# A change to a kernel

A Trainium2 kernel in raw Bass. Each change is traced through the code before it is run; then its result is given, and at the end why.

## The inputs

From the reference program:

~~~python
D_MODEL = 2048
BATCH = 1
SEQ = 256
DEPTH = 1
POOL_WINDOWS = (2, 4, 8, 16)
POOL_GROUPS = 4
POOL_GROUP_DIM = D_MODEL // 16
POOL_WIDTH = POOL_GROUPS * POOL_GROUP_DIM
GDN_HEAD_DIM = 128
GDN_HEADS = (3 * D_MODEL // 8) // GDN_HEAD_DIM
GDN_WIDTH = GDN_HEADS * GDN_HEAD_DIM
GDN_CONV = 4
GDN_CHUNK = 64
LRU_BLOCK_DIM = 128
LRU_WIDTH = D_MODEL - POOL_WIDTH - GDN_WIDTH
LRU_BLOCKS = LRU_WIDTH // LRU_BLOCK_DIM
LRU_CONV = 4
LRU_C = 8.0
IN_SIZES = (POOL_WIDTH, GDN_WIDTH, GDN_WIDTH, GDN_WIDTH, GDN_WIDTH, GDN_HEADS, GDN_HEADS, LRU_WIDTH, LRU_WIDTH)
IN_COLS = POOL_WIDTH + 4 * GDN_WIDTH + 2 * GDN_HEADS + 2 * LRU_WIDTH
D_FF = 3 * D_MODEL
FFN_CONV = 3
EPS = 1e-6
DEPTH_2 = 2
CHUNK = 64
Q_BLOCK = 128
N_BRANCH = 3
BRANCH_WIDTH = D_MODEL // 2
A_NOPE = 128
A_ROPE = 64
A_V = 128
A_HEADS = BRANCH_WIDTH // A_V
A_Q_RANK = D_MODEL // 4
A_KV_RANK = D_MODEL // 8
A_ROPE_THETA = 10000.0
B_DK = 64
B_DV = 128
B_HEADS = BRANCH_WIDTH // B_DV
B_ROT = B_DK // 4
def setup_inputs(seed=0):
    out = dict(first_inputs(seed))
    for name, value in second_inputs(seed + 1).items():
        if name != "x":
            out[name + "_2"] = value
    return out
def setup_inputs(seed=0):
    import zlib
    import numpy as np
    out = dict(_drawn_inputs(seed))
    spreads = {}
    factors = {'norm1_w': 3.225,
     'pool_b': 8.0,
     'gdn_norm_w': 5.776,
     'lru_conv_b': 2.809,
     'lru_ba': 8.0,
     'lru_bx': 8.0,
     'norm2_w': 3.378,
     'g_pre_2': 4.1,
     'a_g_cq_2': 8.0,
     'a_g_ckv_2': 8.0,
     'a_g_q_2': 8.0,
     'a_g_k_2': 8.0,
     'b_g_q_2': 8.0,
     'b_g_k_2': 8.0,
     'b_g_sub_2': 8.0,
     'c_g_q_2': 8.0,
     'c_g_k_2': 8.0,
     'c_rel_bias_2': 4.687}
    for name, (base, spread) in spreads.items():
        noise = np.random.default_rng([zlib.crc32(name.encode()), seed]).standard_normal(out[name].shape)
        drawn = base * np.exp(spread * noise) if base else spread * noise
        out[name] = jnp.asarray(drawn.astype(out[name].dtype))
    for name, factor in factors.items():
        out[name] = (out[name] * factor).astype(out[name].dtype)
    return out
~~~

## The kernel

This version passes the check below. Parts that the changes do not touch are left out, as marked.

~~~python
from contextlib import ExitStack
import concourse.bass as bass
import numpy as np
from concourse import mybir
F32 = mybir.dt.float32
F32R = mybir.dt.float32r
ALU = mybir.AluOpType
ACT = mybir.ActivationFunctionType
LN_EXP = "natural_log_exp_and_others"
P = 128
SEQ = 256
D = 2048
KT = D // P
DFF = 3 * D
EPS = 1e-6
UNIT = KT * P
# ... lines 17 to 21 left out
LB = 6
LRU_C = 8.0
MIX_POOL, MIX_GDN, MIX_LRU = 0, 4, 10
# ... lines 25 to 29 left out
B_GDN, B_POOL, B_LRU, B_WOUT, B_FFN = 0, 6, 7, 10, 14
FFN_BODIES = 12
# ... lines 32 to 80 left out
        S = Semaphores(nc)
# ... lines 82 to 84 left out
        def at_least(eng, name, value):
            if isinstance(value, int) and value <= 0:
                return
            eng.wait_ge(S[name], value)
# ... lines 89 to 96 left out
        ident, ones, ones64 = shared[:, 0:P], shared[:, P:2 * P], shared[:, 2 * P:3 * P]
        eps = sb("eps", 1)
# ... lines 99 to 101 left out
        bank = [ctx.enter_context(nc.psum_tensor(f"bank{i}", [P, 512], F32)) for i in range(2)]
        m = [ctx.enter_context(nc.psum_tensor(f"m{i}", [P, 512], F32)) for i in range(6)]
        def load_unit(sp, n, b, src, cols=UNIT):
# ... lines 105 to 111 left out
        def split_hi(act, n, b, cols=UNIT):
            at_least(act, f"raw_full{b}", 16 * n + 16)
            at_least(act, "unit_done", 4 * n + b - 1)
            for c in parts(cols):
                act.activation(w_hi[:, b % 2, c], raw[:, b, c], ACT.Copy).then_inc(S["hi_done"], 1)
        def split_lo_part(dve, n, b, k, cols=UNIT):
            c = parts(cols)[k]
            dve.wait_ge(S["hi_done"], 8 * n + 2 * b + k + 1)
            dve.tensor_tensor(w_lo[:, b % 2, c], raw[:, b, c], w_hi[:, b % 2, c].bitcast(F32),
                              ALU.subtract).then_inc(S["lo_done"], 1)
        def split_lo(dve, n, b, cols=UNIT):
            for k in range(2):
                split_lo_part(dve, n, b, k, cols)
        def unit(pe, n, b, act_of, outs, ready=None):
            total = sum(g[2] for g in outs)
            pe.wait_ge(S["lo_done"], 8 * n + 2 * b + 1)
            for o, t0, nt, start, stop in outs:
                for k in range(t0, t0 + nt):
                    if k == first_tiles(total):
                        pe.wait_ge(S["lo_done"], 8 * n + 2 * b + 2)
                    if ready is not None:
                        ready(k)
                    a_hi, a_lo = act_of(k)
                    c = slice(k * P, (k + 1) * P)
                    pe.matmul(o, w_hi[:, b % 2, c], a_hi, start=start and k == t0, stop=False)
                    pe.matmul(o, w_hi[:, b % 2, c], a_lo, start=False, stop=False)
                    last = pe.matmul(o, w_lo[:, b % 2, c], a_hi, start=False, stop=stop and k == t0 + nt - 1)
            last.then_inc(S["unit_done"], 1)
        def unit_tiles(pe, n, b, act_of, o, k0, k1):
            for k in range(k0, k1):
                if k in (0, first_tiles(KT)):
                    pe.wait_ge(S["lo_done"], 8 * n + 2 * b + (1 if k == 0 else 2))
                a_hi, a_lo = act_of(k)
                c = slice(k * P, (k + 1) * P)
                pe.matmul(o, w_hi[:, b % 2, c], a_hi, start=k == 0, stop=False)
                pe.matmul(o, w_hi[:, b % 2, c], a_lo, start=False, stop=False)
                last = pe.matmul(o, w_lo[:, b % 2, c], a_hi, start=False, stop=k == KT - 1)
            if k1 == KT:
                last.then_inc(S["unit_done"], 1)
        def of(buf, base=0):
            return lambda k: (buf[:, base + k, 0:SEQ], buf[:, base + k, SEQ:2 * SEQ])
# ... lines 153 to 160 left out
        def scaled(dve, dst, src):
            return dve.tensor_tensor(dst, src[:, 0:SEQ], rn[:, :], ALU.mult)
# ... lines 163 to 167 left out
        def add_squares(pool, j, width=SEQ):
# ... lines 169 to 183 left out
        def sum_squares(pe, j, width=SEQ):
# ... lines 185 to 195 left out
        def normed(pe, ns):
            return lambda k: pe.wait_ge(S["h_lo"], KT * ns + k + 1)
# ... lines 198 to 200 left out
def first_block(nc, t, ctx, S, g):
    sb, at_least = g["sb"], g["at_least"]
    load_unit, split_hi, split_lo, split_lo_part, unit, unit_tiles, of = (
        g[k] for k in ("load_unit", "split_hi", "split_lo", "split_lo_part", "unit", "unit_tiles", "of"))
    x, h, ident, ones, eps = (g[k] for k in ("x", "h", "ident", "ones", "eps"))
    bank, m, shared, mixed = g["bank"], g["m"], g["shared"], g["mixed"]
    gained_hi, gained_lo, scaled, normed, square_tile, add_squares, sum_squares, factor_act = (
        g[k] for k in ("gained_hi", "gained_lo", "scaled", "normed", "square_tile", "add_squares", "sum_squares",
                       "factor_act"))
    rn, tn, sqx = g["rn"], g["tn"], g["sqx"]
    with ExitStack() as scope:
# ... lines 212 to 216 left out
        v1 = buf("v1", V1_COLS)
        def vec(name, k=None, n=1):
            a, cols = V1[name]
            return v1[:, a:a + cols] if k is None else v1[:, bass.ds(a + k, n)]
# ... lines 221 to 245 left out
        oy, zs = buf("oy", SEQ), buf("zs", SEQ)
# ... lines 247 to 258 left out
        pd, py = sig, pre
# ... lines 260 to 322 left out
        def _(act):
# ... lines 324 to 392 left out
            def mix(j, side):
# ... lines 394 to 404 left out
                for k, (src, col) in enumerate(((0, egd), (0, bexpg), (2, beta))):
                    for p in range(2):
                        act.activation(kcols[:, 2 * k + p, :], m[1][:, (src + p) * P:(src + p + 1) * P], ACT.Copy,
                                       scale=col[:, p, bass.ds(j, 1)]).then_inc(S["kcols"], 1)
# ... lines 409 to 448 left out
            def gates(i):
                act.preload_act_table_set(LN_EXP)
                for s in range(2):
                    act.wait_ge(S["gate_mm"], 2 * i + s + 1)
                    for k in range(2):
                        act.activation(lg[:, s, k, :], m[s][:, k * SEQ:(k + 1) * SEQ], ACT.Exp, scale=-1.0,
                                       bias=neg_b[:, bass.ds(k * LB + 2 * i + s, 1)]).then_inc(S["lru_ge"], 1)
# ... lines 456 to 471 left out
            def blocks(i, mix):
                n = B_LRU + i
                for s in range(2):
# ... lines 475 to 481 left out
                    act.activation(conv_of[i][:, s, :], lru_in[s], ACT.Identity, bias=vec("lru_cb", blk),
                                   scale=vec("lru_conv", blk * 4 + 3)).then_inc(S["ltap0"], 1)
# ... lines 484 to 503 left out
            def way_out(i):
                for b in range(4):
                    split_hi(act, B_WOUT + i + (b + 1) // 4, (b + 1) % 4)
                    act.wait_ge(S[f"x_add{b % 2}"], 2 * i + b // 2 + 1)
                    square_tile(act, 0, 4 * i + b, b)
                    gained_hi(act, 1, 4 * i + b, vec("norm2", 4 * i + b))
# ... lines 510 to 514 left out
            def ffn_third(third, last):
                n0 = B_FFN + third * FFN_BODIES
                with act.Fori(0, 8) as i:
                    n = n0 + i
                    for s in range(2):
# ... lines 520 to 523 left out
                        act.activation(fg[:, s, :], pre[:, s, :], ACT.Copy,
                                       scale=vec("ffn_conv", 3 * pair + 2)).then_inc(S["ftap0"], 1)
# ... lines 526 to 547 left out
        def _(dve):
# ... lines 549 to 623 left out
            def window_sum(b):
                w = POOL_WINDOWS[b]
                dve.wait_ge(S["pool_u"], b + 1)
                src, at, k = pu[:, :], 1, 0
                while at < w:
# ... lines 629 to 633 left out
                    src, at, k = dst, 2 * at, k + 1
# ... lines 635 to 820 left out
            def recur(i):
# ... lines 822 to 829 left out
                two = bass.ds(MIX_LRU + 2 * i, 2)
# ... lines 831 to 878 left out
            def ffn_third(third, last):
                n0 = B_FFN + third * FFN_BODIES
# ... lines 881 to 923 left out
        def _(pe):
            def tr(out_, in_):
                return pe.transpose(out_, in_, ident)
            def free(i, b):
                at_least(pe, "u_done", 4 * i + b - 1)
# ... lines 929 to 933 left out
            def filler(n, free, first=0):
                at = [8 * first]
# ... lines 936 to 1090 left out
            def way_out(n, i, added, third=None):
                for b in range(4):
                    at_least(pe, f"x_add{b % 2}", added + 2 * i + b // 2)
                    if third is not None and b < 2:
                        up_done(third, b)
                    unit(pe, n, b, of(mixed), [(bank[b % 2][:, 0:SEQ], 0, KT, True, True)],
                         products(third) if third is not None and b == 0 else None)
# ... lines 1098 to 1105 left out
            def ffn_third(third, last):
                n0 = B_FFN + third * FFN_BODIES
# ... lines 1108 to 1133 left out
                with pe.Fori(1, 4) as i:
                    down(i, False)
            with pe.Fori(0, THIRDS - 1) as third:
                ffn_third(third, False)
            ffn_third(THIRDS - 1, True)
L_PRE, L_A, L_B, L_C, L_OUT, L_BODIES = 0, 2, 6, 22, 46, 50
L_COMB = (14, 30, 38)
F_PRE, F_A, F_COMB_A, F_B, F_COMB_B, F_C, F_COMB_C, F_OUT, F_ALL = 0, 6, 14, 30, 62, 78, 110, 126, 142
# ... lines 1142 to 1147 stand in the diff
V2_AT = KT
OUT_PARTS = ((0, 4), (4, 8), (8, 12), (12, 14), (14, 15), (15, 16))
def layer_constants():
# ... lines 1151 to 1157 left out
    def table(dim, theta, period):
# ... lines 1159 to 1161 left out
        cos, sin = np.ones((P, SEQ), f), np.zeros((P, SEQ), f)
# ... lines 1163 to 1168 left out
    mask = np.concatenate([np.where(np.arange(P)[None] // GC <= q, 0.0, NEG),
                           np.where(np.arange(SEQ)[None] // GC <= q + 2, 0.0, NEG)], 1).astype(np.float32)
# ... lines 1171 to 1177 stand in the diff
        g[k] for k in ("gained_hi", "gained_lo", "scaled", "normed", "square_tile", "add_squares", "sum_squares",
                       "factor_act"))
    with ExitStack() as scope:
# ... lines 1181 to 1195 left out
        p_t = buf("p_t", 3 * P)
        v_tok = buf("v_tok", [2, SEQ])
        zs = buf("zs2", [2, SEQ])
        bias_t = buf("bias_t", 3 * P)
        stat = buf("stat", [4, 4])
# ... lines 1201 to 1205 left out
        oy = buf("oy2", SEQ)
        lat_rs = sgy[:, 0:3, :]
        r1 = kr[:, :]
        def vec(l, name, n=None):
            a, cols = V2[name]
            return v2[:, bass.ds(l * V2_COLS + V2_AT + a, n or cols)]
# ... lines 1212 to 1220 left out
        def head_no(l, br, hd):
            return l * 3 * NH + br * NH + hd
        def v_no(l, br, i):
            return l * (2 * NH + NH // 2) + (0, NH // 2, NH // 2 + NH)[br] + i
# ... lines 1225 to 1228 left out
        def walk(eng, l, pair_body, head_body, comb_body, latents, pair_hooks, pair_tail, head_hooks, head_tail):
# ... lines 1230 to 1232 left out
            def later_pair(i):
                def hooks(k):
                    pair_tail(l, i - 2, k)
                    pair_hooks(l, i - 1, k)
                return hooks
            with eng.Fori(2, pairs) as i:
# ... lines 1239 to 1246 stand in the diff
                    head_hooks(l, br, i - 1, k)
                    head_tail(l, br, i - 2, k)
                return hooks
            def last_head(br, i):
                def hooks(k):
                    if k % 2 == 0:
                        step = 2 * (i % 2) + k // 2
                        if i < 2:
                            later_head(br, NH)(step)
                        else:
                            head_tail(l, br, NH - 1, step)
# ... lines 1258 to 1280 left out
        def _(sp):
# ... lines 1282 to 1312 left out
            for i, (a, b) in enumerate(OUT_PARTS):
                sp.wait_ge(S["bank0"], last + (b + 1) // 2)
                sp.wait_ge(S["bank1"], last + b // 2)
                sp.dma_start(out[:, a:b, :], x[:, a:b, :]).then_inc(S["out"], 16)
            sp.wait_ge(S["raw_full0"], 16 * (N_FIRST + NL * L_BODIES + 1))
            sp.wait_ge(S["out"], 16 * len(OUT_PARTS))
        @block.gpsimd
        def _(pool):
# ... lines 1321 to 1323 left out
            for k in range(KT):
                pool.tensor_tensor(x[:, k, :], x[:, k, :], r1, ALU.mult).then_inc(S["final_r"], 1)
# ... lines 1326 to 1331 stand in the diff
                    pool.tensor_tensor(zs[:, e, :], pre[:, 7 + e, :], sig[:, e, :], ALU.mult).then_inc(S["z_silu"], 1)
                with pool.Fori(0, NH // 2) as i:
                    for e in range(2):
                        T = head_no(l, BR_A, 2 * i + e)
                        gated(T, e, T if e == 0 else T - 1)
                with pool.Fori(0, NH) as i:
                    gated(head_no(l, BR_B, i), 0, head_no(l, BR_B, i))
                with pool.Fori(0, NH) as i:
                    pool.wait_ge(S["max0"], 2 * head_no(l, BR_C, i))
                    pool.dma_start(bias_t[:, :], t["bias"][l * NH + i, :, :]).then_inc(S["bias_in"], 16)
                    pool.wait_ge(S["bias_in"], 16 * (l * NH + i) + 16)
                    pool.tensor_tensor(bias_t[:, :], bias_t[:, :], mask, ALU.add).then_inc(S["bias_ok"], 1)
# ... lines 1344 to 1347 left out
        def _(act):
# ... lines 1349 to 1366 left out
            def norm(br, T, B=None):
# ... lines 1368 to 1371 left out
                act.activation(rs, m[0][:, :].rearrange("p (k s) -> p k s", k=2), ACT.Ln, bias=eps[:, 0:1],
                               scale=1.0 / (64 if br == BR_B else P)).then_inc(S["h_ln"], 1)
# ... lines 1374 to 1424 left out
            def head_hooks(l, br, j, k):
                T, B = head_no(l, br, j), b_no(l, j)
                if k == 0:
                    norm(br, T, B)
                elif k == 1:
                    z_sigmoid(T, 0)
                elif k == 2:
                    v_copy(T, v_no(l, br, j), m[0][:, 0:SEQ], v_tok[:, 0, :])
                    exponentials(br, T, B)
# ... lines 1434 to 1481 left out
            def comb_body(l, br, i, hooks, split_y=False):
                n = base(l) + L_COMB[br] + i
                for b in range(4):
                    split_hi(act, n + (b + 1) // 4, (b + 1) % 4, (HALF, UNIT)[b % 2])
                    hooks(b)
                    if b % 2 == 0:
                        act.wait_ge(S["bank0"], 2 * (n - N_FIRST) + b // 2 + 1)
                        act.activation(sg[:, b // 2, :], sg[:, b // 2, :], ACT.Sigmoid).then_inc(S["gate_sig"], 1)
                if split_y:
                    act.wait_ge(S["y_done"], l * 2 * KT + KT + 2 * i + 2)
                    act.activation(mid[:, bass.ds(2 * i + 8, 2), 0:SEQ], y[:, bass.ds(2 * i, 2), :], ACT.Copy).then_inc(S["y_hi"], 1)
# ... lines 1493 to 1501 stand in the diff
                        act.wait_ge(S["lam_ss"], l + 1)
# ... lines 1503 to 1531 stand in the diff
        def _(dve):
# ... lines 1533 to 1539 left out
            def z_one(T, e):
                dve.wait_ge(S["z_e"], T + 1)
                dve.tensor_scalar(sig[:, e, :], sig[:, e, :], 1e18, 1.0, ALU.min, ALU.add).then_inc(S["z_1p"], 1)
# ... lines 1543 to 1577 left out
            def divide(br, T, B):
# ... lines 1579 to 1582 left out
                dve.reciprocal(stat[:, 2, 0:nstat], stat[:, 1, 0:nstat]).then_inc(S["recip"], 1)
                dve.wait_ge(S["recip"], T + 1)
                if br == BR_B:
                    dve.tensor_scalar(stat[:, 2, 2:4], stat[:, 2, 2:4], lam[:, 4:5], None, ALU.mult).then_inc(S["b_lam"], 1)
                    dve.wait_ge(S["b_lam"], B + 1)
                for k, (a, b) in enumerate(((0, P), (P, 3 * P))):
                    dve.tensor_scalar(sc[:, 0, a:b], sc[:, 0, a:b], stat[:, 2, k:k + 1], None, ALU.mult).then_inc(S["p_norm"], 1)
                if br == BR_B:
                    dve.wait_ge(S["p_norm"], 2 * T + 2)
                    for k, (a, b) in enumerate(((0, P), (P, 3 * P))):
                        dve.scalar_tensor_tensor(sc[:, 0, a:b], sc[:, 1, a:b], stat[:, 2, 2 + k:3 + k], sc[:, 0, a:b],
                                                 ALU.mult, ALU.add).then_inc(S["b_diff"], 1)
            def gate_out(br, T, B, e):
                dve.wait_ge(S["o_mm"], T + 1)
                dve.wait_ge(S["lo_out"], T)
                dve.wait_ge(S["hi_out"], T)
                if br == BR_B:
                    dve.wait_ge(S["b_rs"], B + 1)
                    dve.scalar_tensor_tensor(oy[:, :], m[2][:, 0:SEQ], gq[:, 4:5], ors, ALU.mult, ALU.mult).then_inc(S["b_on"], 1)
                    dve.wait_ge(S["b_on"], B + 1)
                dve.wait_ge(S["z_silu"], T + 1)
                dve.tensor_tensor(oy[:, :], oy[:, :] if br == BR_B else m[2][:, 0:SEQ], zs[:, e, :], ALU.mult).then_inc(S["o_gated"], 1)
            def out_lo(T, slot):
                dve.wait_ge(S["hi_out"], T + 1)
                dve.wait_ge(S["o_gated"], T + 1)
                dve.tensor_tensor(mid[:, slot, SEQ:2 * SEQ], oy[:, :].unsqueeze(1), mid[:, slot, 0:SEQ].bitcast(F32),
                                  ALU.subtract).then_inc(S["lo_out"], 1)
            def pair_rope(pair):
# ... lines 1611 to 1615 left out
                for k, r in enumerate((slice(0, 64), slice(64, P))):
                    dve.tensor_tensor(qk[r, k, :], rope[r, 0, :], rope[r, 1, :], ALU.add).then_inc(S["qr_rope"], 1)
# ... lines 1618 to 1638 left out
            def head_hooks(l, br, j, k):
                T, B = head_no(l, br, j), b_no(l, j)
                if k == 0:
                    norm(l, br, T, B, 0)
                    z_one(T, 0)
                elif k == 1:
                    if br == BR_B:
                        rotate(T, B)
                elif k == 2:
                    maxima(br, T, B)
                else:
                    divide(br, T, B)
            def head_tail(l, br, j, k):
                T, B = head_no(l, br, j), b_no(l, j)
                if k == 2:
                    gate_out(br, T, B, 0)
                elif k == 3:
                    out_lo(T, place(br, j))
# ... lines 1657 to 1664 stand in the diff
                        dve.wait_ge(S["qr_rs"], pair + 1)
                        dve.wait_ge(S["qr_pre"], pair + 1)
                        dve.scalar_tensor_tensor(rope[:, 0, :], pre[:, 2, :], gq[:, 1:2], ors, ALU.mult, ALU.mult).then_inc(S["qr_n"], 1)
                    if b < 2:
                        at_least(dve, "z_silu", head_no(l, BR_A, 2 * i))
                        evict(dve, n, b, pre[:, 7 + b, :])
            def head_body(l, br, i, hooks):
                n, T = base(l) + (L_B, L_C)[br - 1] + i, head_no(l, br, i)
                for b in range(4):
# ... lines 1674 to 1678 left out
                    elif b == 2:
                        dve.wait_ge(S["v_tr"], v_no(l, br, i))
# ... lines 1681 to 1683 left out
            def comb_body(l, br, i, hooks, split_y=False):
# ... lines 1685 to 1697 left out
                        dve.tensor_tensor(y[:, j, :], sg[:, s, :].unsqueeze(1), bank[1][:, 0:SEQ].unsqueeze(1), ALU.mult).then_inc(S["bank1"], 1)
                    else:
                        dve.tensor_tensor(yt[:, s, :], sg[:, s, :], bank[1][:, 0:SEQ], ALU.mult).then_inc(S["bank1"], 1)
                        dve.wait_ge(S["bank1"], 2 * (n - N_FIRST) + s + 1)
                        dve.tensor_tensor(y[:, j, :], y[:, j, :], yt[:, s, :].unsqueeze(1), ALU.add).then_inc(S["y_done"], 1)
                if split_y:
                    dve.wait_ge(S["y_done"], l * 2 * KT + KT + 2 * i + 2)
                    dve.wait_ge(S["y_hi"], 6 * l + i + 1)
                    two = bass.ds(2 * i + 8, 2)
                    dve.tensor_tensor(mid[:, two, SEQ:2 * SEQ], y[:, bass.ds(2 * i, 2), :], mid[:, two, 0:SEQ].bitcast(F32),
                                      ALU.subtract).then_inc(S["y_lo"], 1)
            for l in range(NL):
                n0 = base(l)
                def gains():
                    dve.wait_ge(S["v2_in"], 16)
                    dve.wait_ge(S["lam0_in"], 16)
                    for k, (name, scale) in enumerate((("aq_n", A_SCALE), ("aq_r", A_SCALE), ("bq", B_SCALE), ("cq_h", C_SCALE))):
                        dve.tensor_scalar(gq[:, k:k + 1], vec(l, name), scale, None, ALU.mult).then_inc(S["gq"], 1)
                    dve.tensor_scalar(gq[:, 4:5], vec(l, "bsub"), lam0[:, l, 1:2], None, ALU.mult).then_inc(S["gq"], 1)
                    lv = vec(l, "lam")
                    dve.tensor_tensor(lam[:, 0:2], lv[:, 0:4:2], lv[:, 1:4:2], ALU.mult).then_inc(S["lam_p"], 1)
                def lambdas():
                    dve.wait_ge(S["lam_e"], l + 1)
                    dve.tensor_tensor(lam[:, 4:5], lam[:, 3:4], lam[:, 2:3], ALU.subtract).then_inc(S["lam_d"], 1)
# ... lines 1722 to 1727 stand in the diff
                    if b == 0:
                        if l == 0:
                            final_factor()
                        dve.wait_ge(S["norm_r"], 2 * l + 9)
                    elif b == 1:
# ... lines 1733 to 1758 stand in the diff
                        dve.wait_ge(S["kr_s"], 2 * l + 2)
# ... lines 1760 to 1779 stand in the diff
        def _(pe):
            def lat(first, n):
                return lambda k: (mid[:, LAT + first + k % n, 0:SEQ], mid[:, LAT + first + k % n, SEQ:2 * SEQ])
            def free(n, b):
                pe.wait_ge(S[f"bank{b % 2}"], 2 * (n - N_FIRST) + b // 2)
            def norm(T, sums=ones):
# ... lines 1786 to 1788 left out
            def score(br, T, B, e):
                pe.wait_ge(S["max0"], 2 * T)
# ... lines 1791 to 1803 left out
            def transpose_v(V, heads, dst):
                pe.wait_ge(S["v_tok"], V)
# ... lines 1806 to 1809 left out
            def transpose_p(br, T, B):
                if br == BR_B:
                    pe.wait_ge(S["b_diff"], 2 * B + 2)
                else:
                    pe.wait_ge(S["p_norm"], 2 * T + 2)
                pe.wait_ge(S["p_t"], T)
                for k in range(3):
                    mm = pe.transpose(m[5][:, k * P:(k + 1) * P], sc[:, 0, k * P:(k + 1) * P], ident)
                mm.then_inc(S["p_tr"], 1)
            def product(T, V, e):
                pe.wait_ge(S["p_t"], T + 1)
                pe.wait_ge(S["v_tok"], V + 1)
                pe.wait_ge(S["o_gated"], T)
                v0, v1 = v_tok[:, e, 0:P], v_tok[:, e, P:2 * P]
                pe.matmul(m[2][:, P:2 * P], v1, p_t[:, 2 * P:3 * P], start=True, stop=False)
                pe.matmul(m[2][:, P:2 * P], v0, p_t[:, P:2 * P], start=False, stop=True)
                pe.matmul(m[2][:, 0:P], v0, p_t[:, 0:P], start=True, stop=True).then_inc(S["o_mm"], 1)
            def pair_hooks(l, j, k):
                T, pair = head_no(l, BR_A, 2 * j), l * (NH // 2) + j
                if k == 0:
                    norm(T)
                    pe.wait_ge(S["qr_n"], pair + 1)
                    pe.matmul(m[1][:, 0:SEQ], rot_a, rope[:, 0, :], start=True, stop=True).then_inc(S["qr_rot"], 1)
                elif k == 1:
                    norm(T + 1)
                    pe.wait_ge(S["bank1"], 2 * (base(l) - N_FIRST) + 2 * (L_A + j) + 2)
                    transpose_v(v_no(l, BR_A, j), 2, m[4])
# ... lines 1837 to 1839 left out
                elif k == 2:
                    score(BR_A, T + 1, None, 1)
                    transpose_p(BR_A, T, None)
                else:
                    transpose_p(BR_A, T + 1, None)
                    product(T, v_no(l, BR_A, j), 0)
            def pair_tail(l, j, k):
                if k == 0:
                    product(head_no(l, BR_A, 2 * j + 1), v_no(l, BR_A, j), 1)
            def head_hooks(l, br, j, k):
                T, B = head_no(l, br, j), b_no(l, j)
                if k == 0:
                    pe.wait_ge(S["v_tok"], v_no(l, br, j))
                    norm(T, ones if br == BR_C else ones64)
                elif k == 1:
                    if br == BR_B:
                        pe.wait_ge(S["qk_n"], 2 * T + 2)
                        pe.matmul(m[1][:, :], rot_b, rope.rearrange("p k s -> p (k s)"), start=True, stop=True).then_inc(S["b_rot"], 1)
                elif k == 2:
                    pe.wait_ge(S["h_ln"], T + 1)
                    transpose_v(v_no(l, br, j), 1, m[0])
                    score(br, T, B, 0)
            def head_tail(l, br, j, k):
                T, B = head_no(l, br, j), b_no(l, j)
                if k == 0:
                    transpose_p(br, T, B)
                elif k == 1:
                    product(T, v_no(l, br, j), 0)
                elif k == 2 and br == BR_B:
                    pe.wait_ge(S["b_sq"], B + 1)
                    pe.matmul(m[1][:, 0:SEQ], ones, osq, start=True, stop=True).then_inc(S["b_ss"], 1)
            def pair_body(l, i, hooks):
                n, pair = base(l) + L_A + i, l * (NH // 2) + i
                for b in range(4):
                    hooks(b)
                    if b == 3:
                        pe.wait_ge(S["qr_sq"], pair + 1)
                        pe.matmul(m[1][:, SEQ:2 * SEQ], ones64, osq, start=True, stop=True).then_inc(S["qr_ss"], 1)
                        pe.wait_ge(S["v_tok"], v_no(l, BR_A, i))
                    free(n, b)
# ... lines 1880 to 1889 stand in the diff
                n = base(l) + (L_B, L_C)[br - 1] + i
                for b in range(4):
                    hooks(b)
                    free(n, b)
                    unit(pe, n, b, of(h), [(bank[b % 2][:, 0:SEQ], 0, KT, True, True)])
            def comb_body(l, br, i, hooks, split_y=False):
                n = base(l) + L_COMB[br] + i
                for b in range(4):
                    hooks(b)
                    free(n, b)
                    if b % 2 == 0:
                        unit(pe, n, b, of(h), [(bank[0][:, 0:SEQ], 0, KT, True, True)])
                        continue
                    if b == 1:
                        pe.wait_ge(S["lo_out"], head_no(l, br, NH))
# ... lines 1905 to 1931 stand in the diff
                walk(pe, l, pair_body, head_body, comb_body, latents, pair_hooks, pair_tail, head_hooks, head_tail)
# ... lines 1933 to 1949 stand in the diff
def rows(v, n):
    return v.reshape(n, P).T
# ... lines 1952 to 1954 left out
def first_layout(i):
    w_in = i["w_in"][0]
    cat = np.concatenate
    at = np.cumsum([0, 512, 768, 768, 768, 768, 6, 6, 768, 768])
    part = [w_in[:, a:b] for a, b in zip(at[:-1], at[1:])]
# ... lines 1960 to 1974 left out
    v1 = cat([rows(i["norm1_w"][0], KT), rows(i["norm2_w"][0], KT), rows(i["final_norm_w"], KT), conv,
# ... lines 1976 to 1986 left out
def layer_layout(i):
    cat = np.concatenate
    full, kr, uq, ukv, br, v2, bias = [], [], [], [], [], [rows(i["final_norm_w"], KT)], []
    cuts = np.cumsum([0, 512, 256, 64] + [1024] * 5 + [1024] * 4 + [3 * D])
    for l in range(NL):
        w = i["w_in_2"][l]
        cq, ckv, k_r, az, bq, bk, bv, bz, cqh, ck, cv, cz, gate = [w[:, a:b] for a, b in zip(cuts[:-1], cuts[1:])]
# ... lines 1994 to 2037 left out
~~~

## The check

Each version is built for the chip and then run in the instruction-level simulator with its race detector on. The run must end, and the outputs must be finite and agree with the reference within bounds. A version can fail by a data race, a semaphore race, a deadlock, NaN or inf, wrong values, a read of memory that it has not written, or a refusal by the build. The simulator fills memory that was never written with NaN and refuses most reads of bytes that still belong to an earlier tile.

## Change 1, to the kernel above

~~~diff
--- before.py
+++ after.py
@@ -1142,6 +1142,7 @@
 HALF, UQ = 8 * P, 12 * P
 CQ, CKV, AKR = 0, 4, 6
 LAT = 8
+LATENT = ((0, 4), (4, 2), (6, 1))
 A_SCALE, B_SCALE, C_SCALE = 192.0 ** -0.5, 64.0 ** -0.5, 128.0 ** -0.5
 BR_A, BR_B, BR_C = 0, 1, 2
 SLOT = (0, 8, 0)
@@ -1171,7 +1172,8 @@
     return np.concatenate([rot(64, 32), rot(64, 8), mask, *table(64, 10000.0, 64), *table(16, 500000.0, 64)], 1)
 def hybrid_layers(nc, t, out, ctx, S, g):
     sb, at_least = g["sb"], g["at_least"]
-    load_unit, split_hi, split_lo, unit, of = (g[k] for k in ("load_unit", "split_hi", "split_lo", "unit", "of"))
+    load_unit, split_hi, split_lo, split_lo_part, unit, unit_tiles, of = (
+        g[k] for k in ("load_unit", "split_hi", "split_lo", "split_lo_part", "unit", "unit_tiles", "of"))
     x, h, ident, ones, ones64, eps = (g[k] for k in ("x", "h", "ident", "ones", "ones64", "eps"))
     bank, m, sqx, tn, rn, mid = (g[k] for k in ("bank", "m", "sqx", "tn", "rn", "mixed"))
     gained_hi, gained_lo, scaled, normed, square_tile, add_squares, sum_squares, factor_act = (
@@ -1239,8 +1241,8 @@
                 pair_body(l, i, later_pair(i))
             head_body(l, BR_B, 0, later_pair(pairs))
             def second(k):
+                head_hooks(l, BR_B, 0, k)
                 pair_tail(l, pairs - 1, k)
-                head_hooks(l, BR_B, 0, k)
             head_body(l, BR_B, 1, second)
             def later_head(br, i):
                 def hooks(k):
@@ -1326,6 +1328,13 @@
                 pool.wait_ge(S["final_r"], k + 1)
                 pool.tensor_scalar(x[:, k, :], x[:, k, :], v2[:, k:k + 1], None, ALU.mult).then_inc(S["final"], 1)
             for l in range(NL):
+                def latent_add(k, src, count):
+                    pool.wait_ge(S["lat_sq"], 7 * l + src - 8 + 1)
+                    at_least(pool, "lat_acc", 4 * l + count)
+                    pool.tensor_tensor(y[:, k, :], y[:, k, :], y[:, src, :], ALU.add).then_inc(S["lat_acc"], 1)
+                for src in (9, 10, 11):
+                    latent_add(8, src, src - 9)
+                latent_add(12, 13, 3)
                 def gated(T, e, last):
                     pool.wait_ge(S["z_sig"], T + 1)
                     at_least(pool, "o_gated", last)
@@ -1493,9 +1502,31 @@
             for l in range(NL):
                 n0 = base(l)
                 act.preload_act_table_set(LN_EXP)
+                def latent_square(b):
+                    if b < 6:
+                        act.wait_ge(S[f"bank{b % 2}"], 2 * l * L_BODIES + b // 2 + 1)
+                    else:
+                        act.wait_ge(S["kr_raw"], l + 1)
+                    act.activation(y[:, 8 + b, :], y[:, b, :], ACT.Square).then_inc(S["lat_sq"], 1)
+                def latent_factor(part):
+                    src, width = ((m[0][:, 0:SEQ], 4 * P), (m[0][:, SEQ:2 * SEQ], 2 * P), (m[1][:, 0:SEQ], 64))[part]
+                    act.wait_ge(S["lat_ss"], 3 * l + part + 1)
+                    act.activation(lat_rs[:, part, :], src, ACT.Ln, bias=eps[:, 0:1], scale=1.0 / width).then_inc(S["lat_ln"], 1)
+                    act.wait_ge(S["lat_ln"], 3 * l + part + 1)
+                    act.activation(lat_rs[:, part, :], lat_rs[:, part, :], ACT.Exp, scale=-0.5).then_inc(S["lat_rs"], 1)
+                def latent_hi(part):
+                    at, n = LATENT[part]
+                    act.wait_ge(S["lat_n"], 7 * l + at + n)
+                    act.activation(mid[:, LAT + at:LAT + at + n, 0:SEQ], y[:, 8 + at:8 + at + n, :], ACT.Copy).then_inc(S["lat_hi"], 1)
                 for b in range(8):
                     cols = {5: HALF, 6: HALF}.get(b, UNIT)
                     split_hi(act, n0 + (b + 1) // 4, (b + 1) % 4, cols)
+                    if 1 <= b <= 6:
+                        latent_square(b - 1)
+                    if b == 6:
+                        latent_factor(0)
+                    elif b == 7:
+                        latent_hi(0)
                     if l == 0 and b == 0:
                         final_factor()
                     if b == 4:
@@ -1503,29 +1534,27 @@
                         act.activation(lam[:, 2:4], m[1][:, 0:2], ACT.Exp).then_inc(S["lam_e"], 1)
                 def latents(k):
                     if k == 0:
-                        act.wait_ge(S["bank0"], 2 * l * L_BODIES + 4)
-                        act.wait_ge(S["bank1"], 2 * l * L_BODIES + 4)
-                        for a, b in ((0, 4), (4, 6), (6, 7)):
-                            act.activation(y[:, 8 + a:8 + b, :], y[:, a:b, :], ACT.Square).then_inc(S["lat_sq"], 1)
+                        latent_square(6)
+                        latent_factor(1)
                     elif k == 1:
-                        act.wait_ge(S["lat_ss"], l + 1)
-                        for k, (src, width) in enumerate(((m[0][:, 0:SEQ], 4 * P), (m[0][:, SEQ:2 * SEQ], 2 * P), (m[1][:, 0:SEQ], 64))):
-                            act.activation(lat_rs[:, k, :], src, ACT.Ln, bias=eps[:, 0:1], scale=1.0 / width).then_inc(S["lat_ln"], 1)
-                        act.wait_ge(S["lat_ln"], 3 * l + 3)
-                        act.activation(lat_rs[:, :, :], lat_rs[:, :, :], ACT.Exp, scale=-0.5).then_inc(S["lat_rs"], 1)
-                        act.wait_ge(S["lat_n"], 7 * l + 7)
-                        act.activation(mid[:, LAT:LAT + 6, 0:SEQ], y[:, 8:14, :], ACT.Copy).then_inc(S["lat_hi"], 1)
+                        latent_hi(1)
+                        latent_factor(2)
                 walk(act, l, pair_body, head_body, comb_body, latents, pair_hooks, pair_tail, head_hooks, head_tail)
+                split_hi(act, n0 + L_OUT, 1)
                 act.wait_ge(S["y_done"], (l + 1) * 2 * KT)
                 for c in range(2):
                     act.activation(mid[:, 4 * c:4 * c + 4, 0:SEQ], y[:, 8 + 4 * c:12 + 4 * c, :], ACT.Copy).then_inc(S["y_hi"], 1)
-                with act.Fori(0, 4) as i:
+                def way_out(i, first):
                     for b in range(4):
-                        split_hi(act, n0 + L_OUT + i + (b + 1) // 4, (b + 1) % 4)
+                        if not first or b > 0:
+                            split_hi(act, n0 + L_OUT + i + (b + 1) // 4, (b + 1) % 4)
                         if l + 1 < NL:
                             act.wait_ge(S[f"bank{b % 2}"], 2 * (l * L_BODIES + L_OUT + i) + b // 2 + 1)
                             square_tile(act, l + 2, 4 * i + b, b)
                             gained_hi(act, l + 3, 4 * i + b, gain(l + 1, 4 * i + b))
+                way_out(0, True)
+                with act.Fori(1, 4) as i:
+                    way_out(i, False)
                 if l + 1 < NL:
                     factor_act(act, 2 * l + 9, l + 2, rn[:, :])
         @block.vector
@@ -1657,8 +1686,13 @@
             def pair_body(l, i, hooks):
                 n, pair = base(l) + L_A + i, l * (NH // 2) + i
                 for b in range(4):
-                    split_lo(dve, n + (b + 1) // 4, (b + 1) % 4, {1: UQ, 2: HALF}.get(b, UNIT))
-                    hooks(b)
+                    if b < 3:
+                        split_lo(dve, n, b + 1, {1: UQ, 2: HALF}.get(b, UNIT))
+                        hooks(b)
+                    else:
+                        split_lo_part(dve, n + 1, 0, 0)
+                        hooks(b)
+                        split_lo_part(dve, n + 1, 0, 1)
                     if b in (1, 2):
                         z_one(head_no(l, BR_A, 2 * i + b - 1), b - 1)
                     elif b == 3:
@@ -1722,6 +1756,20 @@
                     dve.wait_ge(S["lam_d"], 2 * l + 1)
                     dve.tensor_tensor(lam[:, 4:5], lam[:, 4:5], lam0[:, l, 0:1], ALU.subtract).then_inc(S["lam_d"], 1)
                     dve.wait_ge(S["lam_d"], 2 * l + 2)
+                def latent_normed(part):
+                    dve.wait_ge(S["lat_rs"], 3 * l + part + 1)
+                    gains_of = (vec(l, "cq"), vec(l, "ckv"), vec(l, "ak_r"))[part]
+                    at, n = LATENT[part]
+                    for k in range(n):
+                        dve.scalar_tensor_tensor(y[:, 8 + at + k, :], y[:, at + k, :], gains_of[:, k:k + 1], lat_rs[:, part, :],
+                                                 ALU.mult, ALU.mult).then_inc(S["lat_n"], 1)
+                def latent_lo(part):
+                    at, n = LATENT[part]
+                    two = slice(LAT + at, LAT + at + n)
+                    dve.wait_ge(S["lat_hi"], 2 * l + part + 1)
+                    dve.wait_ge(S["lat_n"], 7 * l + at + n)
+                    dve.tensor_tensor(mid[:, two, SEQ:2 * SEQ], y[:, 8 + at:8 + at + n, :], mid[:, two, 0:SEQ].bitcast(F32),
+                                      ALU.subtract).then_inc(S["lat_lo"], 1)
                 for b in range(8):
                     n = n0 + b // 4
                     split_lo(dve, n0 + (b + 1) // 4, (b + 1) % 4, {5: HALF, 6: HALF}.get(b, UNIT))
@@ -1733,26 +1781,26 @@
                         gains()
                     elif b == 5:
                         lambdas()
-                    if b < 6:
+                    if b < 4:
                         evict(dve, n, b % 4, y[:, b, :])
-                    elif b == 7:
+                    elif b < 6:
+                        dve.wait_ge(S["unit_done"], 4 * n + b - 4 + 1)
+                        scaled(dve, y[:, b, :], bank[b % 2]).then_inc(S[f"bank{b % 2}"], 2)
+                    elif b == 6:
+                        latent_normed(0)
+                    else:
                         dve.wait_ge(S["unit_done"], 4 * n + 4)
-                        scaled(dve, y[:, 6, :], bank[0]).then_inc(S["bank0"], 1)
-                dve.tensor_copy(stat[:, 3, 3:4], eps[:, 0:1]).then_inc(S["bank1"], 1)
+                        scaled(dve, y[:, 6, :], m[3]).then_inc(S["kr_raw"], 1)
                 def latents(k):
-                    if k == 1:
+                    if k == 0:
+                        latent_lo(0)
+                        latent_normed(1)
+                    elif k == 1:
+                        latent_lo(1)
+                        latent_normed(2)
+                    elif k == 2:
                         dve.wait_ge(S["const2_in"], 16)
-                        dve.wait_ge(S["lat_rs"], l + 1)
-                        for k in range(4):
-                            dve.scalar_tensor_tensor(y[:, 8 + k, :], y[:, k, :], vec(l, "cq")[:, k:k + 1], lat_rs[:, 0, :], ALU.mult, ALU.mult).then_inc(S["lat_n"], 1)
-                        for k in range(2):
-                            dve.scalar_tensor_tensor(y[:, 12 + k, :], y[:, 4 + k, :], vec(l, "ckv")[:, k:k + 1], lat_rs[:, 1, :], ALU.mult, ALU.mult).then_inc(S["lat_n"], 1)
-                        dve.scalar_tensor_tensor(y[:, 14, :], y[:, 6, :], vec(l, "ak_r"), lat_rs[:, 2, :], ALU.mult, ALU.mult).then_inc(S["lat_n"], 1)
-                        dve.wait_ge(S["lat_hi"], l + 1)
                         dve.wait_ge(S["lat_n"], 7 * l + 7)
-                        dve.tensor_tensor(mid[:, LAT:LAT + 6, SEQ:2 * SEQ], y[:, 8:14, :], mid[:, LAT:LAT + 6, 0:SEQ].bitcast(F32),
-                                          ALU.subtract).then_inc(S["lat_lo"], 1)
-                    elif k == 3:
                         dve.wait_ge(S["kr_rot"], l + 1)
                         dve.tensor_tensor(y[:, 15, :], m[5][:, 0:SEQ], sin_a, ALU.mult).then_inc(S["kr_s"], 1)
                         dve.tensor_tensor(y[:, 14, :], y[:, 14, :], cos_a, ALU.mult).then_inc(S["kr_s"], 1)
@@ -1760,20 +1808,25 @@
                         dve.wait_ge(S["final"], KT)
                         dve.tensor_tensor(kr[:, :], y[:, 14, :], y[:, 15, :], ALU.add).then_inc(S["kr"], 1)
                 walk(dve, l, pair_body, head_body, comb_body, latents, pair_hooks, pair_tail, head_hooks, head_tail)
+                split_lo(dve, n0 + L_OUT, 1)
                 for c in range(2):
                     dve.wait_ge(S["y_hi"], 6 * l + c + 5)
                     dve.tensor_tensor(mid[:, 4 * c:4 * c + 4, SEQ:2 * SEQ], y[:, 8 + 4 * c:12 + 4 * c, :],
                                       mid[:, 4 * c:4 * c + 4, 0:SEQ].bitcast(F32), ALU.subtract).then_inc(S["y_lo"], 1)
-                with dve.Fori(0, 4) as i:
+                def way_out(i, first):
                     n = n0 + L_OUT + i
                     for b in range(4):
-                        split_lo(dve, n + (b + 1) // 4, (b + 1) % 4)
+                        if not first or b > 0:
+                            split_lo(dve, n + (b + 1) // 4, (b + 1) % 4)
                         dve.wait_ge(S["unit_done"], 4 * n + b + 1)
                         ft = bass.ds(4 * i + b, 1)
                         dve.tensor_tensor(x[:, ft, :], x[:, ft, :], bank[b % 2][:, 0:SEQ].unsqueeze(1), ALU.add).then_inc(S[f"bank{b % 2}"], 1)
                         if l + 1 < NL:
                             dve.wait_ge(S[f"bank{b % 2}"], 2 * (l * L_BODIES + L_OUT + i) + b // 2 + 1)
                             gained_lo(dve, l + 3, 4 * i + b, gain(l + 1, 4 * i + b))
+                way_out(0, True)
+                with dve.Fori(1, 4) as i:
+                    way_out(i, False)
                 dve.wait_ge(S["bank0"], 2 * (l + 1) * L_BODIES)
                 dve.wait_ge(S["bank1"], 2 * (l + 1) * L_BODIES)
         @block.tensor
@@ -1880,10 +1933,11 @@
                     if b < 2:
                         unit(pe, n, b, of(h), [(bank[b][:, 0:SEQ], 0, KT, True, True)])
                     elif b == 2:
-                        pe.wait_ge(S["lat_lo"], l + 1)
+                        pe.wait_ge(S["lat_lo"], 2 * l + 1)
                         unit(pe, n, 2, lat(CQ, 4), [(bank[0][:, 0:SEQ], 0, 4, True, True), (bank[0][:, SEQ:2 * SEQ], 4, 4, True, True),
                                                     (m[1][:, 0:SEQ], 8, 4, True, True)])
                     else:
+                        pe.wait_ge(S["lat_lo"], 2 * l + 2)
                         unit(pe, n, 3, lat(CKV, 2), [(bank[1][:, 0:SEQ], 0, 2, True, True), (bank[1][:, SEQ:2 * SEQ], 2, 2, True, True),
                                                      (m[4][:, 0:SEQ], 4, 2, True, True), (m[4][:, SEQ:2 * SEQ], 6, 2, True, True)])
             def head_body(l, br, i, hooks):
@@ -1905,27 +1959,36 @@
                     unit(pe, n, b, of(mid, SLOT[br]), [(bank[1][:, 0:SEQ], 0, 8, True, True)])
             for l in range(NL):
                 n0 = base(l)
+                def latent_sum(part):
+                    if part < 2:
+                        at_least(pe, "lat_ln", 3 * l + part)
+                        pe.wait_ge(S["lat_acc"], 4 * l + (3, 4)[part])
+                        pe.matmul(m[0][:, part * SEQ:(part + 1) * SEQ], ones, y[:, (8, 12)[part], :], start=True,
+                                  stop=True).then_inc(S["lat_ss"], 1)
+                    else:
+                        pe.wait_ge(S["lat_sq"], 7 * l + 7)
+                        pe.wait_ge(S["lam_e"], l + 1)
+                        pe.matmul(m[1][:, 0:SEQ], ones64, y[:, 14, :], start=True, stop=True).then_inc(S["lat_ss"], 1)
                 for b in range(8):
                     n, bb = n0 + b // 4, b % 4
                     if b == 3:
                         pe.wait_ge(S["lam_p"], l + 1)
                         pe.matmul(m[1][:, 0:2], ones64, lam[:, 0:2], start=True, stop=True).then_inc(S["lam_ss"], 1)
-                    if b == 7:
-                        unit(pe, n, bb, of(h, 8), [(bank[0][:, 0:SEQ], 0, 8, False, True)])
+                    if b == 6:
+                        latent_sum(0)
+                        at_least(pe, "max0", 2 * head_no(l, BR_A, 0))
+                        unit(pe, n, bb, of(h), [(m[3][:, 0:SEQ], 0, 8, True, False)])
+                    elif b == 7:
+                        unit(pe, n, bb, of(h, 8), [(m[3][:, 0:SEQ], 0, 8, False, True)])
                     else:
                         free(n, bb)
-                        nt = 8 if b == 6 else KT
-                        unit(pe, n, bb, of(h), [(bank[bb % 2][:, 0:SEQ], 0, nt, True, b != 6)], normed(pe, l + 2) if b == 0 else None)
+                        unit(pe, n, bb, of(h), [(bank[bb % 2][:, 0:SEQ], 0, KT, True, True)], normed(pe, l + 2) if b == 0 else None)
                 def latents(k):
-                    if k == 1:
-                        pe.wait_ge(S["lat_sq"], 3 * l + 3)
-                        for k in range(4):
-                            pe.matmul(m[0][:, 0:SEQ], ones, y[:, 8 + k, :], start=k == 0, stop=k == 3)
-                        for k in range(2):
-                            pe.matmul(m[0][:, SEQ:2 * SEQ], ones, y[:, 12 + k, :], start=k == 0, stop=k == 1)
-                        pe.wait_ge(S["lam_e"], l + 1)
-                        pe.matmul(m[1][:, 0:SEQ], ones64, y[:, 14, :], start=True, stop=True).then_inc(S["lat_ss"], 1)
-                    elif k == 3:
+                    if k == 0:
+                        latent_sum(1)
+                    elif k == 1:
+                        latent_sum(2)
+                    elif k == 2:
                         pe.wait_ge(S["lat_n"], 7 * l + 7)
                         pe.wait_ge(S["const2_in"], 16)
                         pe.matmul(m[5][:, 0:SEQ], rot_a, y[:, 14, :], start=True, stop=True).then_inc(S["kr_rot"], 1)
@@ -1933,17 +1996,21 @@
                 def split_parts(k):
                     k = (k + 8) % KT
                     return mid[:, k, 0:SEQ], mid[:, k, SEQ:2 * SEQ]
-                def y_split(k):
-                    if k in (0, 8, 12):
-                        pe.wait_ge(S["y_lo"], 6 * l + {0: 4, 8: 5, 12: 6}[k])
-                def way_out(i, first):
+                def way_out(i, b0):
                     n = n0 + L_OUT + i
-                    for b in range(4):
+                    for b in range(b0, 4):
                         free(n, b)
-                        unit(pe, n, b, split_parts, [(bank[b % 2][:, 0:SEQ], 0, KT, True, True)], y_split if first and b == 0 else None)
-                way_out(0, True)
+                        unit(pe, n, b, split_parts, [(bank[b % 2][:, 0:SEQ], 0, KT, True, True)])
+                n = n0 + L_OUT
+                for k0, k1, lo in ((0, 8, 4), (8, 12, 5), (12, 16, 6)):
+                    for b in range(2):
+                        if k0 == 0:
+                            free(n, b)
+                        pe.wait_ge(S["y_lo"], 6 * l + lo)
+                        unit_tiles(pe, n, b, split_parts, bank[b][:, 0:SEQ], k0, k1)
+                way_out(0, 2)
                 with pe.Fori(1, 4) as i:
-                    way_out(i, False)
+                    way_out(i, 0)
                 if l + 1 < NL:
                     sum_squares(pe, l + 2)
 OUTER = ((1, SEQ, D), "float32")
~~~

### Trace

1. The diff, in order.
 - Adds the constant LATENT and imports `split_lo_part` and `unit_tiles`, both already taken from `g` in `first_block`.
 - `second(k)`: head_hooks now runs before pair_tail, on every engine.
 - Pool: `latent_add` on y[8..13], new semaphore lat_acc.
 - ACT: squares, factors and hi copies in parts (y[8..14], lat_rs, m[0], m[1], mid[8..13]); lat_sq 3 to 7 per layer, lat_rs 1 to 3, lat_hi 1 to 2, new kr_raw. The split for L_OUT unit 1 is hoisted, and the first way_out is peeled.
 - DVE: pair_body splits unit (n+1,0) in halves around hooks(3). Units 4 and 5 bump their bank by 2, y[6] comes from m[3], the latents are in parts, and way_out is peeled.
 - PE: lat_lo waits 2l+1 and 2l+2, `latent_sum`, units 6 and 7 into m[3], first two out units interleaved by `unit_tiles`.

2. Bank counts. Before: bank0 got 3 evicts plus one at b=7, and bank1 got 3 plus the `stat` copy, 4 each over two bodies. Now b=0,2 give bank0 2 and b=4 gives 2, total 4; bank1 the same from b=1,3,5. `free(n0+2, b)` for b = 0 and 1 asks 4 relative to the layer: met. ACT's square(4) asks 3, and the jump from 2 to 4 meets it after y[4] is written. Units 6 and 7 no longer use bank0, so no later wait covers an unread bank. An increment of 2 on a VectorE instruction is unusual: the Trainium skill's constraint list says compute semaphores increment by 1. The printed helper takes a value as argument, and nothing printed refuses 2. This stays a small risk.

3. Prelude order as a machine. ACT trip b: split_hi(b+1) waits until unit b-1 is done; square(b-1) waits for DVE's evict b-1, which follows split_lo(b), whose hi half ACT wrote in trip b-1. No cycle for b=1..5. At b=6 ACT splits unit 7 (waits unit 5), squares y[5], then waits lat_ss 3l+1. PE gives that before unit 6, from lat_acc 4l+3, which needs squares 0..3 only. DVE b=6 splits unit 7, then waits lat_rs 3l+1. At b=7 ACT splits (n0+2,0) after unit 6 and takes latent_hi(0) with lat_n 7l+4, from DVE's b=6. DVE b=7 then waits for unit 7. Every wait has an earlier supplier.

4. Pool accumulation. src=9 waits lat_sq 7l+2, so y[8] and y[9] are both written; src=10 waits 7l+3 and lat_acc 4l+1; src=11 waits 7l+4 and 4l+2; the pair 12,13 waits 7l+6 and 4l+3. The in-place chain therefore waits each time, and the total is 4 per layer. y is SBUF, so GpSimd may touch it. Is y[8] overwritten by latent_normed(0) while PE or Pool reads? lat_rs 3l+1 follows lat_ss, which follows the matmul and all three adds. y[12], y[13] wait lat_rs 3l+2; y[14] waits 3l+3. Pool's earlier final loop has DVE and `kr` as partners and is later awaited by `S["final"], KT`; its head lines are left out.

5. m[0]. latent_sum(1) writes the other half of the bank that ACT reads for part 0. A collision? `at_least(pe, "lat_ln", 3 * l + part)` with part=1 asks 3l+1, so the read has ended. Its start clears bits over the bank, as the Trainium skill's PSUM page states, but part 0 is already a finished sum.

6. m[1]. pair_body unit 2 writes m[1][:,0:SEQ] and now waits only lat_lo 2l+1, which DVE gives in latents(0), before ACT's Ln of part 2 reads m[1]. Does PE overwrite it? On PE, hooks(b) precedes the unit, and in latents(2) PE waits lat_n 7l+7. That seventh increment follows lat_rs 3l+3, hence the Ln. Only body i=0 has this hazard, and there the hook closes it. The lambda columns of m[1] are covered by lam_e in latent_sum(2).

7. m[3]. Unit 6 starts with start True, stop False; unit 7 continues with False, True, nothing between them on m[3]. For l=0 the max0 wait is skipped, but PE has passed `normed`, which follows x complete from the first block; the first block's m[3] lines are left out. For l≥1, 2*head_no(l,0,0) counts all earlier heads. The next writer, score, is in pair_hooks one body later; DVE's read of m[3] led to kr_raw, lat_sq 7, lat_n 7, kr_rot, which PE has passed.

8. First pair body. Hook 0: ACT square(6) on kr_raw, factor(1) on lat_ss 3l+2; DVE latent_lo(0) on lat_hi 2l+1, normed(1). Hook 1: latent_hi(1) on lat_n 7l+6, from DVE hook 0; PE sum(2) on lat_sq 7l+7; DVE lo(1), normed(2). Hook 2: PE rotates y[14] into m[5]; DVE waits kr_rot, and its split of unit 3 beforehand needs units 0 and 1 only, which PE finished before hook 2. y[14] is rewritten by cos after kr_rot, so PE's read has ended. Unit 2 reads mid[8..11] (part 0), unit 3 mid[12..13] after 2l+2: the right halves. const2_in moved to hook 2, before its first DVE use, sin_a.

9. Halved split in pair_body b=3. The lo_done sequence stays 8(n+1)+1, +2; ACT has both hi halves before its hooks. PE's hooks(3) come before unit 3 and do not need (n+1,0). No cycle.

10. `second`. Every engine swaps alike. PE: norm(B0), then product of the last A head, which needs p_t. ACT's norm(B0) waits for PE's norm, now first as well. v_tok's wait equals all pair copies, already needed by the pair's product in hook 3. z_one's sig slot follows z_e. The ACT and DVE pair_tail bodies are left out; the new order is that of `later_head`, and nothing printed in head_hooks needs a product of the last pair before its tail.

11. Way out. ACT hoists split_hi(n0+L_OUT,1): unit_done 4n, all previous units. DVE hoists its lo half before waiting y_hi, so PE's unit 1 can start. PE order: unit 0 tiles 0-7 (mid 8..15, y_lo 6l+4, four split_y bodies), unit 1 tiles 0-7, then 8-11 (mid 0..3, 6l+5), 12-15 (6l+6). lo_done is asked at k=0 and at k=first_tiles(16); its line is left out, but unit(b) uses the same helper, and any value falls inside the walked range. The groups sit in separate banks; unit_done rises for 0, then 1. ACT and DVE, peeled with b=0's split skipped, then split 2, 3 and (n+1,0): nothing twice, none missing. ACT's rewrite of mid[0..7] follows y_done, after branch C's reads.

12. The riskiest access is m[1] in unit 2 under the weaker lat_lo wait; PE's hook 2 wait on lat_n 7l+7 closes it. What remains is the increment of 2 and the unseen pair_tail lines. No printed line gives a failure, so a pass is forecast.

Verdict before the run: it passes the check (chance of passing: 77 in 100).

### Result

The version passed the check. It also gave the right result on a Trainium2 chip.

## Why change 1 passed

A near version failed with a data race:

~~~text
PsumBankConflict: PSUM bank conflict (core 0): PE WRITE(m0) and the earlier Activation READ(m0) both use PSUM bank 2, partitions 0-31, and nothing orders them: the earlier instruction is Activation instruction #921 and engine PE is only synchronized with Activation instructions through #920.
Prior Instruction I-7688 : ACT Activation wait:S[lat_ss]>=1 out=[dt.float32@sgy_set:[[1024, 128], [1, 256]]] in=[dt.float32@m0_set:[[512, 128], [1, 256]], dt.float32@eps_set:[[1, 128], [1, 1]], 0.001953125, 0] func=ActivationFunctionType.Ln  update:S[lat_ln]++1
[cut]
~~~

From that version to this one (the hunks that bear on the fault; 7 others are left out):

~~~diff
--- before.py
+++ after.py
@@ -1957,4 +1962,5 @@
                 def latent_sum(part):
                     if part < 2:
+                        at_least(pe, "lat_ln", 3 * l + part)
                         pe.wait_ge(S["lat_acc"], 4 * l + (3, 4)[part])
                         pe.matmul(m[0][:, part * SEQ:(part + 1) * SEQ], ones, y[:, (8, 12)[part], :], start=True,
~~~

The easiest place to break is bank `m[0]`. `latent_factor(0)` reads its columns 0:SEQ on ACT, and `latent_sum(1)` then writes columns SEQ:2*SEQ of the same bank from PE. The wait on `lat_acc` 4l+4 does not cover that read: the fourth add needs `lat_sq` 7l+6, which is `square(5)`, and ACT issues the part-0 Ln just after that square.

The near version ran without `at_least(pe, "lat_ln", 3 * l + part)`. Its message names ACT #921, an Ln waiting `lat_ss>=1` with scale 0.001953125 = 1/512, so part 0 of layer 0. It says PE is ordered only through #920, which fits `square(5)`. The PE instruction is not named; `latent_sum(1)` is likely. In this version part 1 waits for `lat_ln` 3l+1, the increment of that Ln.

The deciding rule is in the message and the PSUM page: two engines may not touch one bank and quadrant unordered, even at disjoint columns. The page says a collision raises an error on the chip. The near version on a chip: not run.

Elsewhere, `m[1]` is protected by PE's wait on `lat_n` 7l+7 before unit 2, and `m[3]` by the chain from `kr_raw` to `lat_n` 7l+7.

The trace in hindsight. The forecast was right. Step 5 decided it: it asked about the shared `m[0]` bank and closed it with `lat_ln` 3l+1, the line the near version lacked. Step 12 put the greatest risk in `m[1]`; the near run shows a real break in `m[0]`.

Some parts rested on left-out lines: that the first pair body takes `latents` as hooks (steps 6 and 8), ACT's `pair_body` order (step 9), `score` writing `m[3]` and the first block's use of it (step 7), the pair_tail bodies (step 10), and `first_tiles` (step 11). The pass settles for this program the doubts about the increment of 2 and the swapped `second`.

To carry over. When a sum held in one PSUM bank is split into parts written at different times, check that each later PE write waits for the other engine's read of the earlier part, since disjoint columns do not separate accesses to one bank and quadrant.
